# Load semaphores shared per buffer slot, with cumulative wait targets, in a hand-synchronised ReLU row-sum kernel

A Trainium2 kernel in Tile, reviewed for correctness before it was run.

## The reference

~~~python
import numpy as np
def setup_inputs():
    batch, seq, dim = 32, 512, 1024
    return {
        "x": np.random.randn(batch, seq, dim).astype(np.float32),
    }
def reference(x: np.ndarray) -> np.ndarray:
    relu_x = np.maximum(x, 0)
    return np.sum(relu_x, axis=-1).astype(np.float32)
import numpy as _np_drawn
_drawn = setup_inputs
def setup_inputs():
    _np_drawn.random.seed(223192317)
    return _drawn()
~~~

## The kernel before

This version passed the check below.

~~~python
import concourse.bass as bass
import concourse.tile as tile
from concourse import mybir
F32 = mybir.dt.float32
RELU = mybir.ActivationFunctionType.Relu
MAX, ADD = mybir.AluOpType.max, mybir.AluOpType.add
P = 128
ROWS = 16
NBUF = 3
TWO = [[16], [16], [8, 8], [8, 8], [8, 8], [7, 7], []]
ACT = [0, 0, 0, 0, 0, 2, 8]
DVE = [0, 0, 0, 0, 0, 0, 8]
TAIL = [8, 4]
HEAD, MIDDLE = 254, 518
LAST_DVE, LAST_ACT = 252, 151
MIDDLE_ACT, END_ACT = 214, 321
EARLY = 1
N_MM, MM_COLS = 8, 512
def kernel_body(tc: tile.TileContext, x: bass.AP, out: bass.AP):
    nc = tc.nc
    sems = Semaphores(tc)
    tc.close()
    tc.compile()
    nc.cur_bb = nc.bb_map[tc.start_bb_name]
    body = nc.cur_bb.bb.instructions
    ends = list(body)
    body.clear()
    n_stores = relu_sum(nc, sems, x, out)
    body.extend(ends)
    nc.cur_bb = nc.bb_map[tc.start_bb_name + "_end"]
    nc.cur_bb.bb.instructions.clear()
    nums = sorted(s.num for s in (*sems.loads, sems.act, sems.dve))
    cleared = range(nums[0], nums[-1] + 1)
    assert len(cleared) == len(nums)
    nc.sync.sem_clear(cleared)
    nc.sync.wait_ge(sems.stored, 16 * n_stores).then_inc(sems.stored, -16 * n_stores)
    open_without_barrier(tc, EARLY)
class Semaphores:
    def __init__(self, tc: tile.TileContext):
        n = len(TWO) + len(TAIL) + 4
        self.loads = [tc.alloc_semaphore(f"load{i}") for i in range(n)]
        self.act = tc.alloc_semaphore("act")
        self.dve = tc.alloc_semaphore("dve")
        self.end = self.loads[-1]
        self.stored = tc.alloc_semaphore("stored")
def relu_sum(nc, sems: Semaphores, x: bass.AP, out: bass.AP):
    x_flat = x.flatten_outer_dims()
    N, D = x_flat.shape
    NT = N // P
    NB = len(TWO)
    assert N == P * NT == P * ROWS * (NB + 1)
    assert sum(TAIL) == ROWS - 4
    assert HEAD + MIDDLE + LAST_DVE == D and HEAD == 2 + LAST_DVE
    bufs = [nc.alloc_sbuf_tensor(f"io{i}", [P, ROWS, D], F32) for i in range(NBUF)]
    res = nc.alloc_sbuf_tensor("res", [P, NT], F32)
    n_last = LAST_DVE + LAST_ACT
    last = nc.alloc_sbuf_tensor("last", [P, 2 + n_last + 2], F32)
    N1 = P * ROWS
    xf = x_flat[:N1].rearrange("(p m) d -> p m d", p=P)
    xv = x_flat[N1:].rearrange("(p m) d -> p m d", p=P)
    o_flat = out.rearrange("b s -> (b s)")
    of = o_flat[:N1].rearrange("(p m) -> p m", p=P)
    ov = o_flat[N1:].rearrange("(p m) -> p m", p=P)
    def rows(m, n):
        if m < ROWS:
            return xf[:, m : m + n, :]
        return xv[:, m - ROWS : m - ROWS + n, :]
    def sums(m, n):
        if m < ROWS:
            return of[:, m : m + n], res[:, m : m + n]
        return ov[:, m - ROWS : m - ROWS + n], res[:, m : m + n]
    n_load = n_act = n_dve = n_store = 0
    def load(dst, src, after=None):
        nonlocal n_load
        dma = nc.sync.dma_start(out=dst, in_=src)
        if after:
            dma.wait_op(sems.dve, after[1], "sem-ge")
        dma.then_inc(sems.loads[n_load], 16)
        n_load += 1
        return sems.loads[n_load - 1]
    def store(m, n, act, sem, count):
        nonlocal n_store
        dst, src = sums(m, n)
        if act:
            nc.sync.wait_ge(sems.act, act)
        nc.sync.dma_start(out=dst, in_=src).wait_op(sem, count, "sem-ge").then_inc(
            sems.stored, 16
        )
        n_store += 1
    def act_part(ap, accum_out, after):
        nc.scalar.activation(out=ap, in_=ap, func=RELU, accum_out=accum_out).wait_op(
            *after, "sem-ge"
        ).then_inc(sems.end, 1)
    def dve_part(ap, accum_out, after):
        i = nc.vector.tensor_scalar(
            out=ap,
            in0=ap,
            scalar1=0.0,
            scalar2=None,
            op0=MAX,
            op1=ADD,
            accum_out=accum_out,
        )
        if after is not None:
            i.wait_op(*after, "sem-ge")
        i.then_inc(sems.end, 1)
    def clamp(ap, loaded):
        nonlocal n_act
        if n_act == 0:
            nc.scalar.preload_act_table(RELU).wait_op(loaded, 16, "sem-ge")
            loaded = None
        i = nc.scalar.activation(out=ap, in_=ap, func=RELU)
        if loaded is not None:
            i.wait_op(loaded, 16, "sem-ge")
        i.then_inc(sems.act, 1)
        n_act += 1
    def total(ap, m, n):
        nonlocal n_dve
        nc.vector.tensor_reduce(
            out=res[:, m : m + n], in_=ap, axis=mybir.AxisListType.X, op=ADD
        ).wait_op(sems.act, n_act, "sem-ge").then_inc(sems.dve, 1)
        n_dve += 1
    def act_row(ap, accum_out, loaded):
        nonlocal n_act
        i = nc.scalar.activation(out=ap, in_=ap, func=RELU, accum_out=accum_out)
        if loaded is not None:
            i.wait_op(loaded, 16, "sem-ge")
        i.then_inc(sems.act, 1)
        n_act += 1
    def dve_row(ap, accum_out, loaded):
        nonlocal n_dve
        i = nc.vector.tensor_scalar(
            out=ap,
            in0=ap,
            scalar1=0.0,
            scalar2=None,
            op0=MAX,
            op1=ADD,
            accum_out=accum_out,
        )
        if loaded is not None:
            i.wait_op(loaded, 16, "sem-ge")
        i.then_inc(sems.dve, 1)
        n_dve += 1
    def multiply(done):
        ps = nc.alloc_psum_tensor("ps", [P, MM_COLS], F32)
        rows_of = bufs[(NB - 2) % NBUF]
        for k in range(N_MM):
            i = nc.tensor.matmul(
                ps[:, :], rows_of[:, 0, :P], rows_of[:, 1, :MM_COLS], start=True, stop=True
            )
            if k == 0:
                i.wait_op(sems.dve, done, "sem-ge").then_inc(sems.end, 1)
    freed = []
    m = 0
    for j in range(NB):
        buf = bufs[j % NBUF]
        loaded = load(buf[:, :, :], rows(m, ROWS), j >= NBUF and freed[j - NBUF])
        c = 0
        act_waits = dve_waits = loaded
        for n in TWO[j]:
            clamp(buf[:, c : c + n, :], act_waits)
            total(buf[:, c : c + n, :], m + c, n)
            act_waits = None
            c += n
        for _ in range(ACT[j]):
            act_row(buf[:, c, :], res[:, m + c : m + c + 1], act_waits)
            act_waits = None
            c += 1
        for _ in range(DVE[j]):
            dve_row(buf[:, c, :], res[:, m + c : m + c + 1], dve_waits)
            dve_waits = None
            c += 1
        assert c == ROWS
        freed.append((n_act, n_dve))
        m += ROWS
    multiply(freed[-1][1])
    buf = bufs[NB % NBUF]
    c = 0
    for n in TAIL:
        loaded = load(
            buf[:, c : c + n, :], rows(m, n), None if c else freed[NB - NBUF]
        )
        for i in range(n):
            if i % 2 == 0 or (n == 8 and i == 7):
                act_row(buf[:, c, :], res[:, m : m + 1], loaded if i == 0 else None)
            else:
                dve_row(buf[:, c, :], res[:, m : m + 1], loaded if i == 1 else None)
            c += 1
            m += 1
    flat = buf[:, :, :].rearrange("p c d -> p (c d)")
    src = rows(m, 4).rearrange("p c d -> p (c d)")
    at = c * D
    head = 2 * D + HEAD
    middle = head + MIDDLE
    end = middle + n_last
    loaded = load(flat[:, at : at + head], src[:, :head])
    act_row(buf[:, c, :], res[:, m : m + 1], loaded)
    sums_act = n_act
    dve_row(buf[:, c + 1, :], res[:, m + 1 : m + 2], loaded)
    sums_dve = n_dve
    clamped = flat[:, at + 2 * D : at + head]
    nc.gpsimd.tensor_scalar(
        out=clamped, in0=clamped, scalar1=0.0, scalar2=None, op0=MAX
    ).wait_op(loaded, 16, "sem-ge").then_inc(sems.end, 1)
    for lo, hi, n, first, second in (
        (end, 4 * D, END_ACT, 2 + n_last, 3 + n_last),
        (head, middle, MIDDLE_ACT, 0, 1),
    ):
        loaded = load(flat[:, at + lo : at + hi], src[:, lo:hi])
        act_part(flat[:, at + lo : at + lo + n], last[:, first : first + 1], (loaded, 16))
        dve_part(flat[:, at + lo + n : at + hi], last[:, second : second + 1], (loaded, 16))
    loaded = load(last[:, 2 : 2 + n_last], src[:, middle:end])
    assert loaded is sems.end
    store(0, ROWS, freed[0][0], sems.dve, freed[0][1])
    store(ROWS, NT - ROWS - 2, sums_act, sems.dve, sums_dve)
    all_there = (sems.end, 16 + 6)
    nc.vector.scalar_tensor_tensor(
        out=clamped,
        in0=last[:, : 2 + LAST_DVE],
        scalar=0.0,
        in1=clamped,
        op0=MAX,
        op1=ADD,
        accum_out=res[:, NT - 2 : NT - 1],
    ).wait_op(*all_there, "sem-ge").then_inc(sems.end, 1)
    act_part(last[:, 2 + LAST_DVE :], res[:, NT - 1 : NT], all_there)
    store(NT - 2, 2, 0, sems.end, 16 + 6 + 2)
    return n_store
def open_without_barrier(tc: tile.TileContext, n_loads: int):
    SP = mybir.EngineType.SP
    blocks = tc.nc.main_func.blocks
    opening = blocks[0].instructions
    body = next(b for b in blocks if b.name == tc.start_bb_name).instructions
    for i in list(opening):
        if isinstance(i, (mybir.InstDrain, mybir.InstEventSemaphore)):
            opening.remove(i)
    loads = [i for i in body if i.engine == SP][:n_loads]
    for i in loads:
        assert isinstance(i, mybir.InstDMACopy)
        body.remove(i)
    at = next(n for n, i in enumerate(opening) if i.engine == SP)
    opening[at:at] = loads
_INS = ['x']
_OUTS = [((32, 512), 'float32')]
def kernel(**inputs):
    import numpy as _np
    import concourse.bacc as _bacc
    import concourse.tile as _tile
    from concourse import mybir as _mybir
    from concourse.bass_utils import run_bass_kernel_spmd as _run
    nc = _bacc.Bacc("TRN2", target_bir_lowering=False, num_devices=1)
    arrays, args = {}, []
    for name in _INS:
        a = _np.ascontiguousarray(inputs[name])
        if a.dtype.kind in "iu":
            a = a.astype(_np.int64)
        arrays[f"in_{name}_dram"] = a
        args.append(nc.dram_tensor(f"in_{name}_dram", a.shape, _mybir.dt.from_np(a.dtype), kind="ExternalInput").ap())
    for i, (shape, dtype) in enumerate(_OUTS):
        dt = _mybir.dt.from_np(_np.dtype(dtype))
        args.append(nc.dram_tensor(f"out_{i}_dram", shape, dt, kind="ExternalOutput").ap())
    with _tile.TileContext(nc) as tc:
        kernel_body(tc, *args)
    r = _run(nc, [arrays], core_ids=[0])
    got = tuple(r.results[0][f"out_{i}_dram"] for i in range(len(_OUTS)))
    return got[0]
~~~

## The change

The kernel streams 128 rows per partition through three SBUF buffers, clamps them with ReLU and sums each row on the Scalar and Vector engines. This change stops giving every load its own semaphore. The big loads and the first tail load share one semaphore per buffer slot, and each load returns the cumulative count to wait for. The short loads at the end keep their own semaphores, so the pool falls from 13 to 8 and the final clear covers a shorter range.

~~~diff
--- before.py
+++ after.py
@@ -36,9 +36,9 @@
     nc.sync.wait_ge(sems.stored, 16 * n_stores).then_inc(sems.stored, -16 * n_stores)
     open_without_barrier(tc, EARLY)
 class Semaphores:
     def __init__(self, tc: tile.TileContext):
-        n = len(TWO) + len(TAIL) + 4
+        n = NBUF + len(TAIL) - 1 + 4
         self.loads = [tc.alloc_semaphore(f"load{i}") for i in range(n)]
         self.act = tc.alloc_semaphore("act")
         self.dve = tc.alloc_semaphore("dve")
         self.end = self.loads[-1]
@@ -69,16 +69,19 @@
         if m < ROWS:
             return of[:, m : m + n], res[:, m : m + n]
         return ov[:, m - ROWS : m - ROWS + n], res[:, m : m + n]
     n_load = n_act = n_dve = n_store = 0
+    landed = [0] * len(sems.loads)
     def load(dst, src, after=None):
         nonlocal n_load
         dma = nc.sync.dma_start(out=dst, in_=src)
         if after:
             dma.wait_op(sems.dve, after[1], "sem-ge")
-        dma.then_inc(sems.loads[n_load], 16)
+        k = n_load % NBUF if n_load <= NB else n_load - NB - 1 + NBUF
         n_load += 1
-        return sems.loads[n_load - 1]
+        landed[k] += 16
+        dma.then_inc(sems.loads[k], 16)
+        return sems.loads[k], landed[k]
     def store(m, n, act, sem, count):
         nonlocal n_store
         dst, src = sums(m, n)
         if act:
@@ -106,13 +109,13 @@
         i.then_inc(sems.end, 1)
     def clamp(ap, loaded):
         nonlocal n_act
         if n_act == 0:
-            nc.scalar.preload_act_table(RELU).wait_op(loaded, 16, "sem-ge")
+            nc.scalar.preload_act_table(RELU).wait_op(*loaded, "sem-ge")
             loaded = None
         i = nc.scalar.activation(out=ap, in_=ap, func=RELU)
         if loaded is not None:
-            i.wait_op(loaded, 16, "sem-ge")
+            i.wait_op(*loaded, "sem-ge")
         i.then_inc(sems.act, 1)
         n_act += 1
     def total(ap, m, n):
         nonlocal n_dve
@@ -123,9 +126,9 @@
     def act_row(ap, accum_out, loaded):
         nonlocal n_act
         i = nc.scalar.activation(out=ap, in_=ap, func=RELU, accum_out=accum_out)
         if loaded is not None:
-            i.wait_op(loaded, 16, "sem-ge")
+            i.wait_op(*loaded, "sem-ge")
         i.then_inc(sems.act, 1)
         n_act += 1
     def dve_row(ap, accum_out, loaded):
         nonlocal n_dve
@@ -138,9 +141,9 @@
             op1=ADD,
             accum_out=accum_out,
         )
         if loaded is not None:
-            i.wait_op(loaded, 16, "sem-ge")
+            i.wait_op(*loaded, "sem-ge")
         i.then_inc(sems.dve, 1)
         n_dve += 1
     def multiply(done):
         ps = nc.alloc_psum_tensor("ps", [P, MM_COLS], F32)
@@ -201,18 +204,18 @@
     sums_dve = n_dve
     clamped = flat[:, at + 2 * D : at + head]
     nc.gpsimd.tensor_scalar(
         out=clamped, in0=clamped, scalar1=0.0, scalar2=None, op0=MAX
-    ).wait_op(loaded, 16, "sem-ge").then_inc(sems.end, 1)
+    ).wait_op(*loaded, "sem-ge").then_inc(sems.end, 1)
     for lo, hi, n, first, second in (
         (end, 4 * D, END_ACT, 2 + n_last, 3 + n_last),
         (head, middle, MIDDLE_ACT, 0, 1),
     ):
         loaded = load(flat[:, at + lo : at + hi], src[:, lo:hi])
-        act_part(flat[:, at + lo : at + lo + n], last[:, first : first + 1], (loaded, 16))
-        dve_part(flat[:, at + lo + n : at + hi], last[:, second : second + 1], (loaded, 16))
+        act_part(flat[:, at + lo : at + lo + n], last[:, first : first + 1], loaded)
+        dve_part(flat[:, at + lo + n : at + hi], last[:, second : second + 1], loaded)
     loaded = load(last[:, 2 : 2 + n_last], src[:, middle:end])
-    assert loaded is sems.end
+    assert loaded[0] is sems.end and loaded[1] == 16
     store(0, ROWS, freed[0][0], sems.dve, freed[0][1])
     store(ROWS, NT - ROWS - 2, sums_act, sems.dve, sums_dve)
     all_there = (sems.end, 16 + 6)
     nc.vector.scalar_tensor_tensor(
~~~

## The check

The check is the build for the chip, then a run in the instruction-level simulator with its race detector on. The run must end, and the outputs must be finite and agree with the reference within bounds. The ways it can end:

A. it passes
B. a data race: two accesses to the same memory (SBUF, PSUM or DRAM) that nothing orders, a PSUM bank conflict among them
C. a semaphore race: a wait that different increments can meet, or an increment or clear that is not ordered with a wait and can change what the wait sees
D. deadlock or hang: instructions wait on each other for ever, whether the build finds the cycle, the simulator stops, or the run times out
E. NaN or inf turns up in an output or on the way
F. wrong values: finite, but they differ from the reference by more than the check allows
G. a read of memory that was never written or still holds another tile's data, or an access out of bounds
H. the build refuses the kernel: no space, an operand or instruction that the hardware rules do not allow, or a check of the builder such as low-precision accumulation
I. the chip stops the program with an error

## The review, before the run

**Index map.** There are 13 loads: 7 from `TWO`, 2 from `TAIL`, then head, end, middle and last. `k = n_load % NBUF if n_load <= NB else n_load - NB - 1 + NBUF` with NB = 7 and NBUF = 3 gives 0,1,2,0,1,2,0,1 for loads 0 to 7, then 3,4,5,6,7. The pool has `NBUF + len(TAIL) - 1 + 4` = 8 entries, so index 7 is the last and is `sems.end`. `landed[7]` is 16, so the new assert holds. Load 7 fills `bufs[7 % 3]`, which is slot 1 and matches its semaphore.

**Shared semaphores, the main risk.** Two DMAs in flight on one semaphore would let a wait pass on mixed increments. The Trainium skill's DMA page warns of exactly this. Each reuse was traced:
- Slot 0 carries loads 0, 3 and 6 with targets 16, 32 and 48.
- Slot 1 carries loads 1, 4 and 7 with targets 16, 32 and 48.
- Slot 2 carries loads 2 and 5 with targets 16 and 32.

Load j ≥ 3 waits for `sems.dve` at `freed[j - NBUF][1]`, and load 7 waits on `freed[4]`. The `freed` pairs for trips 0 to 4 are (1,1), (2,2), (4,4), (6,6) and (8,8).

In those trips every row passes through `clamp` then `total`. The first clamp waits on the load semaphore, Scalar increments `sems.act`, `total` waits for `n_act`, Vector increments `sems.dve`, and SP waits on that. The old load has therefore landed, and the only engine waiting on its target has passed that wait, before the next load on that semaphore is issued. No wait can be met by a later load's increments.

Trips 5 and 6 add direct `act_row` and `dve_row` work that this chain would not cover by itself. Neither `freed[5]` nor `freed[6]` gates a load, so this does no harm. Vector waits directly on slot 0 at 48 and slot 1 at 48. Those are final values, and only the clear touches the semaphores afterwards.

**First load.** It is moved to the opening block by `EARLY = 1`. It has no wait, uses slot 0 and is the first increment there. `preload_act_table` waits for 16, and the first activation follows it in Scalar order, as before.

**Short loads.** Load 8 and later have semaphores that no other load uses, and each load adds 16. They write disjoint columns of buffer 1 or the tensor `last`. SP issues them after load 7, whose wait protects the buffer.

**`sems.end`.** It receives 16 from the DMA, 2 from Scalar, 2 from Vector, 1 from GpSimd and 1 from TensorE, which is 22. Both final instructions wait for 22 and add one each, and the last store waits for 24. None of this changes.

**Clear.** `cleared` spans 8 + 2 numbers allocated in a row, a shorter run of the same allocation, so the length assert should hold. SP reaches the clear after the store that waits for 24. Scalar and Vector have then passed all their waits in program order, and GpSimd and TensorE have signalled. Every load increment has been awaited. Clearing 48 is no different from clearing 16.

**Call sites.** All consumers now unpack `*loaded`. `act_part` and `dve_part` already unpacked a pair and now receive it directly. No leftover `(loaded, 16)` or bare `loaded, 16` remains. `landed` is mutated by index, so it needs no `nonlocal`.

**Unchanged.** The addresses, dtypes, matmul into `ps`, partial sums, stores and numerics are untouched. Gating is the same as in the passing version, so no new memory overlap or circular wait appears.

**Least trust.** The reuse of slots 0 and 1 deserves the least trust, because a detector must follow the Scalar, Vector and SP chain to see each increment ordered after the previous wait. Each link of that chain is an explicit semaphore wait.

A 93%, B 1%, C 3%, D 1%, E 0%, F 0%, G 0%, H 2%, I 0%

Forecast: A.

## The result

The version passed the check. It also gave the right result on a Trainium2 chip.

## Why

The change makes several loads share one semaphore. It needs, among other things, that each target on a shared semaphore is unique to its load and that no load's increments can arrive while an earlier target on the same semaphore is still pending. Both conditions follow from the printed lines.

**Which semaphore each load takes.** With `NB` = 7 and `NBUF` = 3, the line `k = n_load % NBUF if n_load <= NB else n_load - NB - 1 + NBUF` sends loads 0 to 7 to 0,1,2,0,1,2,0,1 and loads 8 to 12 to 3,4,5,6,7. The pool `NBUF + len(TAIL) - 1 + 4` has 8 entries, so the last load lands on index 7, which is `sems.end`. The line `assert loaded[0] is sems.end and loaded[1] == 16` checks this at build.

**Which count each load waits for.** `landed[k] += 16` runs before the pair is returned. The targets are 16, 32, 48 on semaphores 0 and 1, and 16, 32 on semaphore 2. Had a consumer kept the constant 16, the first clamp on load 3 would have found semaphore 0 already at 16 and could have read the buffer while load 3 was writing it (not run).

**What keeps two loads off one semaphore at once.** Load j, for j from 3 to 6, carries `dma.wait_op(sems.dve, after[1], "sem-ge")` with `freed[j - NBUF]`. Load 7 uses `freed[NB - NBUF]`, which is `freed[4]`. The Vector counts in `freed[0]` to `freed[4]` are 1, 2, 4, 6 and 8.

In those trips `ACT` and `DVE` are zero, so all rows go through `clamp` and `total`. Scalar waits on the load and increments `sems.act`. `total` waits for that count and increments `sems.dve`, and SP waits for that before issuing the next load of the slot. The earlier load has therefore fully landed and its only waiter has passed. The gate that frees the buffer also frees the semaphore, because both are indexed by the same slot.

**The boundary in the index.** Writing `< NB` in place of `<= NB` would have put load 7 on semaphore 2, next to load 5. SP issues load 7 once `sems.dve` reaches 8, which says nothing about load 5 having landed. Early increments of load 7 could then have helped Scalar's wait for 32 to pass (not run).

**The end and the clear.** `sems.end` collects 16 from its load and 6 from the engines. Both final instructions wait for that 22, and the last store waits for 24. SP reaches `nc.sync.sem_clear(cleared)` after that store. By then Scalar and Vector have passed every load wait in program order, and GpSimd's and TensorE's single increments are part of the 22. The assert on `len(nums)` passed for the shorter run of 10 numbers.

**What the evidence does not settle.** One passing simulator run and one right result on a chip show that this ordering worked there. No run with the slips above is shown, so their exact symptoms are inferred. Nothing shown measures whether the change made the kernel faster.

## On a chip

The Trainium skill's DMA page states that on a chip the engines of one DMA raise its semaphore separately, so two loads in flight on a shared semaphore can satisfy a wait before the earlier data has landed; whether the simulator models those partial increments is not shown. The code closes that gap by ordering each reuse through `sems.dve`, and the chip run gave the right result, though a single right result would not by itself prove the absence of a rare race.

## The review in hindsight

The forecast of A was right. The deciding step was following one slot all the way round, ending in "The old load has therefore landed, and the only engine waiting on its target has passed that wait, before the next load on that semaphore is issued." That covers both halves of the hazard, the data and the pending wait, and it rests on counted `freed` values.

The review also saw that trips 5 and 6 use `act_row` and `dve_row`, where a Vector count would no longer cover all of Scalar's work. It closed this by noting that neither `freed[5]` nor `freed[6]` gates a load. Evaluating the index at load 7, the boundary of `n_load <= NB`, and matching it to `bufs[7 % 3]` settled that buffer and semaphore agree at the last load before the formula switches. No real flaw shows.

## What to carry to other kernels

When loads are changed to share a semaphore, write out for each load its semaphore, its cumulative target and the wait that gates its issue. Then check that this gate implies that the previous load on that semaphore has fully landed and, where the load refills the same buffer, that every engine waiting on its target has passed. The Trainium skill advises one semaphore per in-flight slot, so check that a shared semaphore's index and the buffer index agree, especially at the loads next to the point where the index formula switches.
